# A change to a kernel

A Trainium2 kernel in raw Bass. Each change is traced through the code before it is run; then its result is given, and at the end why.

## The inputs

From the reference program:

~~~python
D_MODEL = 1024
BATCH = 1
SEQ = 256
DEPTH = 2
DEC_BATCH = 8
DEC_SEQ = 4
PAST_LEN = 1024
PAGE_SIZE = 128
N_AB = (DEPTH + 1) // 2
N_C = DEPTH // 2
MLA_HEADS = 8
Q_LORA = 384
KV_LORA = 256
NOPE_DIM = 64
ROPE_DIM = 32
QK_DIM = NOPE_DIM + ROPE_DIM
V_DIM = 64
ROPE_THETA = 10000.0
Q_BLOCK = 128
GLA_HEADS = 4
GLA_DK = 128
GLA_DV = 128
GLA_GATE_RANK = 16
GLA_TAU = 16.0
GLA_CHUNK = 64
S5_GROUP = 16
S5_GROUPS = D_MODEL // S5_GROUP
S5_STATE = 64
DT_MIN = 0.001
DT_MAX = 0.1
D_FF = 4 * D_MODEL
PLE_DIM = 256
EPS = 1e-6
IN_SPLITS = (Q_LORA, KV_LORA, ROPE_DIM, GLA_HEADS * GLA_DK, GLA_HEADS * GLA_DK,
             GLA_HEADS * GLA_DV, GLA_GATE_RANK, GLA_HEADS * GLA_DV)
IN_AB = sum(IN_SPLITS)
MIX_AB = MLA_HEADS * V_DIM + GLA_HEADS * GLA_DV
kernel_name = 'mla_gla_s5_hybrid_step'
~~~

The reference program's inputs, by name, type and shape:

~~~text
x_prompt: float32 [1, 256, 1024]
x_sample: float32 [8, 4, 1024]
cache_ckv: float32 [1, 80, 128, 256]
cache_kpe: float32 [1, 80, 128, 32]
state_gla: float32 [1, 8, 4, 128, 128]
state_s5_re: float32 [1, 8, 64, 64]
state_s5_im: float32 [1, 8, 64, 64]
page_table: int32 [8, 8]
p_prompt: float32 [2, 1, 256, 256]
p_sample: float32 [2, 8, 4, 256]
g_norm_ab: float32 [1, 1024]
w_in_ab: float32 [1, 1024, 2736]
g_qlat: float32 [1, 384]
w_uq: float32 [1, 384, 768]
g_kvlat: float32 [1, 256]
w_ukv: float32 [1, 256, 1024]
g_qh: float32 [1, 96]
g_kh: float32 [1, 96]
w_gla_a2: float32 [1, 16, 512]
b_gla_a: float32 [1, 512]
g_gla_o: float32 [1, 128]
w_out_ab: float32 [1, 1024, 1024]
g_norm_c: float32 [1, 1024]
s5_a_re: float32 [1, 64, 64]
s5_a_im: float32 [1, 64, 64]
s5_log_dt: float32 [1, 64]
s5_b_re: float32 [1, 64, 64, 16]
s5_b_im: float32 [1, 64, 64, 16]
s5_c_re: float32 [1, 64, 16, 64]
s5_c_im: float32 [1, 64, 16, 64]
s5_d: float32 [1, 1024]
w_glu: float32 [1, 1024, 2048]
g_norm_mlp: float32 [2, 1024]
w_up: float32 [2, 1024, 4096]
w_down: float32 [2, 4096, 1024]
g_norm_ple: float32 [2, 1024]
w_ple_gate: float32 [2, 1024, 1024]
w_ple_proj: float32 [2, 256, 1024]
~~~

## The kernel

This version passes the check below. Parts that the changes do not touch are left out, as marked.

~~~python
from contextlib import ExitStack
import numpy as np
import concourse.bass as bass
from concourse import mybir
F32 = mybir.dt.float32
F32R = mybir.dt.float32r
I32 = mybir.dt.int32
ALU = mybir.AluOpType
ACT = mybir.ActivationFunctionType
AX = mybir.AxisListType
P = 128
D, DB = 1024, 8
TP, NS, TS = 256, 8, 4
TN = NS * TS
T = TP + TN
H, NOPE, ROPE, VD = 8, 64, 32, 64
QK = NOPE + ROPE
QB, KB = 3, 2
PAGE, NPG, POOL = 128, 8, 80
NG = NS * NPG // 4
NP = NS * NPG // 2
SLOTS = 34
# ... lines 23 to 28 stand in the diff
JP = TP // TS
EPS = 1e-6
SCALE = float(QK) ** -0.5
RING = 5
WUK = 32 + 256 + 32 + 256
AHEAD = 2
UNIT = 2048
NEG = -1e30
UNITS = (["cq01", "cq2kv0", "kv1x"] + ["gq0", "gq1", "gk0", "gk1", "gv0", "gv1", "gr0", "gr1"]
# ... lines 38 to 40 left out
         + [f"up1_{i}" for i in range(16)] + [f"down1_{i}" for i in range(16)] + ["proj1"] + [f"gate1_{i}" for i in range(4)])
U = {n: i for i, n in enumerate(UNITS)}
SPLITS = [i for i in range(len(UNITS)) if i <= U["gr1"] or U["up0_0"] <= i <= U["up0_15"] or i >= U["glu0"]]
NIN = U["gr1"] + 1
# ... lines 45 to 51 stand in the diff
    for name, n in sizes:
        out[name] = (at, n)
        at += n
    return out, at
CONST, NCONST = lay([("ident", 128), ("tri", 128), ("tri4", 32), ("causal", 384), ("newmask", 32),
                     ("perm", 128), ("cosN", T), ("sinN", T), ("cosC", 256), ("sinC", 256), ("page4", 4),
                     ("seqmask", 8)])
PARAM, NPARAM = lay([("g_ab", 8), ("g_mlp0", 8), ("g_ple0", 8), ("g_mlp1", 8), ("g_ple1", 8),
# ... lines 60 to 68 left out
class Groups:
    def __init__(self):
        self.of = {}
        self.order = {"main": 0, "side": 0}
        self.freed = [0] * 8
    def add(self, name, kind, readers=1, bank=None):
# ... lines 75 to 77 left out
        self.of[name] = (kind, bank, n + 1, self.freed[bank], readers)
        self.order[kind] += 1
        self.freed[bank] += readers
def turns(i):
    return range(3 * i - 3, 3 * i) if 1 <= i <= 4 else range(0)
def plan():
# ... lines 84 to 95 stand in the diff
        for i in range(4):
            main((n, i))
    for u in range(2):
        for tt in range(3):
            main(("gv", u, tt))
# ... lines 101 to 107 stand in the diff
        main(("q", h), 2)
    for h in range(H):
        main(("k", h), 2)
    for h in range(H):
        side(("qss", h))
        side(("qrot", h))
    for tt in range(2):
# ... lines 115 to 143 left out
    for tt in range(1, 3):
# ... lines 145 to 180 left out
    for L in range(2):
# ... lines 182 to 222 left out
def program(nc, ins, outs):
    g = plan()
    ctx = ExitStack()
    with ctx:
        sb = lambda name, n, dt=F32: ctx.enter_context(nc.sbuf_tensor(name, [P, n], dt))
        sem = lambda name: ctx.enter_context(nc.semaphore(name))
        shared = [(f"ring{i}", UNIT) for i in range(RING)] + [("nT", DB * T), ("pT", 2 * T), ("hT", DB * T), ("sq", 4 * T), ("arena", NARENA)]
        with ExitStack() as names:
# ... lines 231 to 235 left out
            split = {n: names.enter_context(nc.sbuf_tensor(f"{n}_split", [P, size], F32R)) for n, size in shared[:-1] + inside}
        with ExitStack() as names:
            inside = [("before", sum(size for _, size in shared[:-1]) + AB["temp"][0])] + [(f"in_hi{i}", UNIT) for i in range(HI[0])] + [("in_nhi", DB * T)]
            assert HI[0] * UNIT <= AB["temp"][1]
            for n, size in inside:
                split[n] = names.enter_context(nc.sbuf_tensor(f"{n}_split", [P, size], F32R))
        with ExitStack() as names:
            inside = [("to_c", sum(size for _, size in shared[:-1]) + S5A["Cre"][0])] + [(f"up_hi{i}", UNIT) for i in range(HI[1])] + [("up_nhi", DB * T), ("up_lo", DB * T)]
            assert HI[1] * UNIT + 2 * DB * T <= S5A["toep"][0] - S5A["Cre"][0]
            for n, size in inside:
                split[n] = names.enter_context(nc.sbuf_tensor(f"{n}_split", [P, size], F32R))
        with ExitStack() as names:
# ... lines 248 to 253 left out
            for n, size in inside:
                split[n] = names.enter_context(nc.sbuf_tensor(f"{n}_split", [P, size], F32R))
        with ExitStack() as names:
# ... lines 257 to 261 left out
            for n, size in inside:
                split[n] = names.enter_context(nc.sbuf_tensor(f"{n}_split", [P, size], F32R))
        whole = {n: sb(n, size) for n, size in shared}
        ring = [whole[f"ring{i}"] for i in range(RING)]
        nT, pT, hT, sq, arena = (whole[n] for n in ("nT", "pT", "hT", "sq", "arena"))
        rs = sb("rs", T)
        const = sb("const", NCONST)
        par = sb("par", NPARAM)
# ... lines 270 to 274 left out
        PS = [ctx.enter_context(nc.psum_tensor(f"ps{i}", [P, 512], F32)) for i in range(8)]
# ... lines 276 to 283 left out
        cst = lambda name, **s: view(const, *CONST[name], **s)
        prm = lambda name, **s: view(par, *PARAM[name], **s)
        bc = lambda ap, shape: ap.broadcast_to(shape)
        by_step = lambda ap: ap.rearrange("p (i j) -> p j i", i=TS)
        h3 = view(hT, 0, DB * T, b=DB, t=T)
        n3 = view(nT, 0, DB * T, b=DB, t=T)
        sq3 = view(sq, 0, 4 * T, b=4, t=T)
        o1024, o96, o128, o1 = (ones[:, i * P:(i + 1) * P] for i in range(4))
        p3 = view(pT, 0, 2 * T, b=2, t=T)
        tA = tmp[:, 0:T]
        tB = tmp[:, T:2 * T]
# ... lines 295 to 304 left out
        gq = ab("gq", h=GH, t=T)
        gk = ab("gk", h=GH, t=T)
        gr = ab("gr", h=GH, t=T)
        gv = ab("gv", t=3, n=512)
# ... lines 309 to 319 left out
        wuk_hi = view(split["sq"], 0, KB * WUK, k=KB, n=WUK)
        wuk_lo = view(split["wuk_lo"], 0, KB * WUK, k=KB, n=WUK)
        pages_hi = view(split["hT"], 0, 2048, s=4, j=2, k=KB, n=PAGE)
        pages_lo = view(split["pages_lo"], 0, 2048, s=4, j=2, k=KB, n=PAGE)
        kpe = ab("kpe", g=NG, k=PAGE)
        qbd = ab("qbd", b=NS, k=4, c=8)
        ga = ab("ga")
        kpen = ab("kpen")
        ctok = ab("ctok")
        snew = ab("snew", b=NS, h=H, t=TS)
# ... lines 330 to 335 stand in the diff
        sq96k = view(arena, kto + 2 * H * T, H * T, h=H, t=T)
        sqlat = view(arena, AB["kh"][0], 5 * T, b=5, t=T)
        vtok = view(arena, kto + 2 * H * T, 1024, t=2, n=512)
        patt = view(arena, kto, 2 * 384, s=2, n=384)
        pTt = view(arena, kto + 768, 2 * 384, s=2, n=384)
        at = kto
# ... lines 342 to 385 left out
        lo_parts = [split[f"ring{i}"] for i in range(RING)]
        in_nhi = view(split["in_nhi"], 0, DB * T, b=DB, t=T)
# ... lines 388 to 398 left out
        def hi_part(v):
            first, slots, name = phase(v)
            if SPLITS[v] == U["proj1"]:
                return split["up1_lo"][:, 0:UNIT]
            slot = (v - first - (SPLITS[v] > U["proj1"])) % slots
            return split[f"{name}{HI_ORDER[slot] if name == 'hi' else slot}"]
# ... lines 405 to 407 left out
        as_whole = lambda ap: ap.bitcast(F32)
# ... lines 409 to 427 left out
        rsi = rs[:, 0:J]
        xt = view(sq, 0, 1024, o=2, r=2, s=SB, b=NS)
        coef = s5("coef")
# ... lines 431 to 449 stand in the diff
        page_in = [sem(f"page_in{i}") for i in range(4)]
        x_in = [sem(f"x_in{i}") for i in range(2)]
        table2_in = sem("table2_in")
# ... lines 453 to 457 left out
        half_pages = NS * NPG // 2
# ... lines 459 to 463 left out
        def result(eng, name):
            kind, bank, n = g.of[name][:3]
            eng.wait_ge(main_ready if kind == "main" else side_ready, n)
            return PS[bank]
        def bank_of(name):
            return evacuated[g.of[name][1]]
        def copied(eng, name, n=None):
            _, bank, _, before, readers = g.of[name]
            eng.wait_ge(evacuated[bank], before + (readers if n is None else n))
        def unit_done(u):
            n = UNITS[u]
            last = {"cq01": "cq1", "cq2kv0": "ckv0", "kv1x": "kpe"}.get(n)
            if last is None:
                if n[:2] in ("gq", "gk", "gr"):
                    last = (n[:2], 2 * int(n[2]) + 1)
                elif n[:2] == "gv":
                    last = ("gv", int(n[2]), 2)
                elif n[:3] == "out":
                    last = ("out", 2 * int(n[3:]) + 1)
                elif n[:2] == "up":
                    last = ("up", int(n[2]), 2 * int(n[4:]) + 1)
                elif n[:4] == "down":
                    last = ("down", int(n[4]), int(n[6:]) // 2)
                elif n[:4] == "proj":
                    last = ("proj", int(n[4]), 7)
                elif n[:4] == "gate":
                    last = ("gate", int(n[4]), 2 * int(n[6:]) + 1)
# ... lines 491 to 496 stand in the diff
        def blocks_of(i, j=None):
            at = 16 * (i // 4) + i % 4
            return slice(at, at + 13, 4) if j is None else slice(at + 8 * j, at + 8 * j + 5, 4)
        def each_block(i, j=None):
            bl = blocks_of(i, j)
            return range(bl.start, bl.stop, bl.step)
        @block.sync
        def _(sp):
# ... lines 505 to 511 stand in the diff
                        sp.wait_ge(main_ready, g.of["ol0"][2])
                    elif u >= RING:
                        sp.wait_ge(main_ready, unit_done(u - RING))
                    sp.dma_start(ring[u % RING][:, :], ins["stream"][u]).then_inc(unit_in[u % RING], 16)
            def page(n):
                return sp.value_load(table2[0:1, n:n + 1], min_val=0, max_val=POOL - 1)
            def page_pairs(lo, hi):
                for p in range(lo, hi):
                    if p >= 4:
                        sp.wait_ge(side_ready, g.of[("kb", p - 4)][2])
                    for j in range(2):
# ... lines 523 to 533 stand in the diff
            copied(sp, ("su", GH - 1, 0))
            copied(sp, ("su", GH - 1, 1))
            value_pages(sp, page, first_pages[1::2], values_first[1])
            value_pages(sp, page, second_pages[1::2], values_second[1])
            sp.wait_ge(side_ready, g.of[("kb", NP - 1)][2])
            sp.dma_start(hT[:, :], ins["x_by_step"]).then_inc(x_again, 16)
            sp.wait_ge(main_ready, g.of["ol0"][2])
            value_pages(sp, page, last_pages[1::2], values_last[1])
            weights(first, len(UNITS))
            for lo, hi in ((0, 2), (2, 4), (4, 6), (6, 7), (7, 8)):
                sp.wait_ge(h_gated, 16 + hi)
                sp.dma_start(outs["y"][:, lo * T:hi * T], hT[:, lo * T:hi * T]).then_inc(y_out, 16)
            sp.wait_ge(y_out, 16 * 5)
        @block.gpsimd
        def _(pool):
            for i, v in enumerate((1.0 / 1024, 1.0 / 96, 1.0 / 128, 1.0)):
                pool.memset(ones[:, i * P:(i + 1) * P], v).then_inc(ones_set, 1)
            pool.memset(eps[:, :], EPS).then_inc(ones_set, 1)
            pool.memset(ga[0:32, :], 1.0).then_inc(ga_one, 1)
            pool.memset(ctok[:, 256:257], 1.0).then_inc(value_ones, 1)
            pool.memset(ab("qbd"), 0.0).then_inc(qbd_zero, 1)
            pool.memset(ab("qpe"), 0.0).then_inc(qbd_zero, 1)
            pool.dma_start(table[0:1, :], ins["table"]).then_inc(table_in, 16)
# ... lines 557 to 566 stand in the diff
            pool.dma_start(pT[:, :], ins["p"][0]).then_inc(p_in0, 16)
            pool.wait_ge(ckvn_ready, 1)
            pool.dma_start(outs["ckv"], ab("ckvn")).then_inc(out_done, 16)
            copied(pool, "kpe")
            pool.dma_start(outs["kpe"], kpen[64:96, :]).then_inc(out_done, 16)
            for p in range(AHEAD):
                pool.wait_ge(page_hi, p + 1)
                pool.tensor_tensor(pages_lo[:, p % 4].rearrange("p j k n -> p (j k n)"), pages[:, p % 4].rearrange("p j k n -> p (j k n)"),
                                   as_whole(pages_hi[:, p % 4].rearrange("p j k n -> p (j k n)")), ALU.subtract).then_inc(first_split, 1)
            pool.wait_ge(main_ready, g.of[("k", H - 1)][2])
            pool.wait_ge(wuk_hi_ready, 2)
            for cols in (slice(32, 288), slice(320, WUK)):
                pool.tensor_tensor(wuk_lo[:, :, cols], wuk[:, :, cols], as_whole(wuk_hi[:, :, cols]), ALU.subtract).then_inc(wuk_split, 1)
# ... lines 580 to 582 left out
            pool.wait_ge(main_ready, g.of[("att", H - 1)][2])
# ... lines 584 to 623 left out
            def link(ins):
                step[0] += 1
                ins.then_inc(pool_step, 1)
                pool.wait_ge(pool_step, step[0])
# ... lines 628 to 667 left out
        def _(pe):
            def bank(name):
                _, b, _, before, _ = g.of[name]
                if before:
                    pe.wait_ge(evacuated[b], before)
                return PS[b]
            def ready(ins, name):
                ins.then_inc(main_ready if g.of[name][0] == "main" else side_ready, 1)
# ... lines 676 to 692 left out
            def sumsq_of_two(k):
                ps = bank(("ss", k))
                pe.wait_ge(squares_added, 3 * LATE.index(k) + 3)
                pe.matmul(ps[:, 0:T], o1024, sq3[:, 0], start=True, stop=False)
                ready(pe.matmul(ps[:, 0:T], o1024, sq3[:, 1], start=False, stop=True), ("ss", k))
            def split_unit(name):
                u = U[name]
                v = SPLITS.index(u)
                pe.wait_ge(unit_split, v + 1)
                return hi_part(v), lo_parts[u % RING]
            def project_split(name, w, col, width, rhs, wait=None, blocks=DB, last=True, first=True):
                ps = bank(name) if first else PS[g.of[name][1]]
                which = range(blocks) if isinstance(blocks, int) else blocks
                wh, wl = (x[:, 0:which.stop * width].rearrange("p (k n) -> p k n", n=width) for x in w)
                for k in which:
                    if wait:
                        wait(k)
                    xh, xl = rhs(k)
                    pe.matmul(ps[:, 0:T], wh[:, k, col:col + P], xh, start=first and k == which[0], stop=False)
                    pe.matmul(ps[:, 0:T], wh[:, k, col:col + P], xl, start=False, stop=False)
                    mm = pe.matmul(ps[:, 0:T], wl[:, k, col:col + P], xh, start=False, stop=last and k == which[-1])
                if last:
                    ready(mm, name)
# ... lines 716 to 718 left out
            in_split = lambda k: (in_nhi[:, k], nlo[:, k])
            def split_wait(k):
                return lambda b: pe.wait_ge(n_split, 8 * k + b + 1)
            def up_first_units(L, rhs, use):
                for last in range(2):
                    for u in range(2):
                        w = split_unit(f"up{L}_{u}")
                        for c in range(2):
                            project_split(("up", L, 2 * u + c), w, P * c, 256, rhs, split_wait(use) if u == c == 0 else None,
                                          blocks=range(7, 8) if last else range(7), first=last == 0, last=last == 1)
                    if not last:
                        sumsq_of_two(1 + 3 * L)
            def project(name, w, col, m, width, rhs, wait=None, base=0, off=0, blocks=DB, last=True, first=True):
                ps = bank(name) if first else PS[g.of[name][1]]
                which = range(blocks) if isinstance(blocks, int) else blocks
                wv = w[:, off:off + which.stop * width].rearrange("p (k n) -> p k n", n=width)
                for k in which:
                    if wait:
                        wait(k)
                    mm = pe.matmul(ps[base:base + m, 0:T], wv[:, k, col:col + m], rhs(k), start=first and k == which[0], stop=last and k == which[-1])
                if last:
                    ready(mm, name)
# ... lines 741 to 769 stand in the diff
                    copied(pe, f"cq{i}" if first == 0 else f"ckv{i}")
                    mm = pe.matmul(ps[:, 0:T], o1, sqlat[:, first + i], start=i == 0, stop=i == n - 1)
                ready(mm, name)
            for n in ("gq", "gk"):
                for u in range(2):
                    w = split_unit(f"{n}{u}")
                    for c in range(2):
                        project_split((n, 2 * u + c), w, P * c, 256, in_split)
            for u in range(2):
                wh, wl = (x[:, 0:2048].rearrange("p (k n) -> p k n", n=256) for x in split_unit(f"gv{u}"))
# ... lines 780 to 845 left out
            ident = cst("ident")
# ... lines 847 to 1088 left out
            def mlp(L):
                if L == 1:
# ... lines 1091 to 1095 left out
                    for i in range(8):
                        for half in range(2):
                            w = split_unit(f"down{L}_{2 * i + half}")
                            project_split(("down", L, i), w, 0, P, lambda k: (a2hi[:, 16 * half + k], a2lo[:, 16 * half + k]),
                                          (lambda k: pe.wait_ge(a_split, 16 * half + k + 1)) if i == 0 else None,
                                          blocks=16, first=half == 0, last=half == 1)
# ... lines 1102 to 1146 left out
            def ple(L):
                if L == 1:
                    wp = split_unit(f"proj{L}")
                    pe.wait_ge(p_split, 1)
                    w = split_unit(f"gate{L}_0")
                    project_split(("proj", L, 0), wp, 0, D, lambda k: (phi[:, k], plo[:, k]), blocks=2)
                    project_split(("gate", L, 0), w, 0, 256, nsplit, split_wait(4), blocks=range(7), last=False)
                    sumsq_of_two(5)
                    project_split(("gate", L, 0), w, 0, 256, nsplit, split_wait(4), blocks=range(7, 8), first=False)
                    for i in range(1, 8):
                        project_split(("proj", L, i), wp, P * i, D, lambda k: (phi[:, k], plo[:, k]), blocks=2)
                        if i and i % 2 == 0:
                            w = split_unit(f"gate{L}_{i // 2}")
                        project_split(("gate", L, i), w, P * (i % 2), 256, nsplit)
                    return
                pe.wait_ge(p_in0, 16)
                wp = unit(f"proj{L}")
                for i in range(8):
                    project(("proj", L, i), wp, P * i, P, D, lambda k: p3[:, k], blocks=2)
                    if i == 0:
# ... lines 1167 to 1173 stand in the diff
                        b_turned(n)
                    if i:
                        sumsq_part(3, i - 1)
                    if i >= 5:
# ... lines 1178 to 1242 left out
        def _(act):
            step = [0]
            def link(ins):
                step[0] += 1
                ins.then_inc(act_step, 1)
                act.wait_ge(act_step, step[0])
            def squares(k):
                for b in range(DB):
                    square(k, b)
            def h_final(k, b):
                if k == 0:
                    act.wait_ge(x_in[b // 4], 16)
                elif k in (1, 2, 5):
                    copied(act, ("out", b) if k == 1 else ("down", k // 3, b))
                else:
                    act.wait_ge(h_gated, 8 * (k - 3) + b + 1)
            def square(k, b):
# ... lines 1260 to 1266 left out
                act.activation(sq3[:, slot], h3[:, b], ACT.Square).then_inc(sq_ready, 1)
            def gained_hi(k, b, gain, to=nhi):
                h_final(k, b)
                act.activation(to[:, b], h3[:, b], ACT.Copy, scale=gain[:, b:b + 1]).then_inc(n_hi, 1)
            def rsqrt(out, name, rows=P, scale=1.0, width=T):
                ps = result(act, name)
                link(act.activation(out, ps[0:rows, 0:width], ACT.Ln, scale=scale, bias=eps[0:rows, :]))
                act.activation(out, out, ACT.Exp, scale=-0.5).then_inc(bank_of(name), 1)
            def table_with_exp_and_ln():
                act.add_instruction(mybir.InstLoadActFuncSet(name=nc.get_next_instruction_name(), act_func_set_id=6, engine=mybir.EngineType.Activation))
            parts = [0]
            def hi_unit(u):
                while parts[0] < len(SPLITS) and SPLITS[parts[0]] <= u:
                    v = parts[0]
                    parts[0] += 1
                    first, slots, _ = phase(v)
                    slots += SPLITS[v] > U["proj1"]
                    act.wait_ge(unit_in[SPLITS[v] % RING], 16 * (SPLITS[v] // RING + 1))
                    if v - slots >= first:
                        act.wait_ge(main_ready, unit_done(SPLITS[v - slots]))
                    act.activation(hi_part(v)[:, :], ring[SPLITS[v] % RING][:, :], ACT.Copy).then_inc(hi_ready, 1)
            def in_ahead(name):
# ... lines 1289 to 1333 stand in the diff
            for cols in (slice(32, 288), slice(320, WUK)):
                act.activation(wuk_hi[:, :, cols], wuk[:, :, cols], ACT.Copy).then_inc(wuk_hi_ready, 1)
            def hi_page(p):
                act.wait_ge(page_in[p % 4], 32 * (p // 4 + 1))
                act.activation(pages_hi[:, p % 4], pages[:, p % 4], ACT.Copy).then_inc(page_hi, 1)
            result(act, ("gr", GH - 1))
            copied(act, "kpe")
            act.activation(sq96k[64:96], bc(kpen[64:96, :].unsqueeze(1), [32, H, T]), ACT.Square).then_inc(kpe_squared, 1)
            for h in range(H):
                ps = result(act, ("q", h))
                act.activation(sq96[0:QK, h], ps[0:QK, 0:T], ACT.Square).then_inc(bank_of(("q", h)), 1)
# ... lines 1345 to 1348 left out
            for h in range(H):
                ps = result(act, ("k", h))
                act.activation(sq96k[0:NOPE, h], ps[0:NOPE, 0:T], ACT.Square).then_inc(bank_of(("k", h)), 1)
# ... lines 1352 to 1389 left out
            for q in range(4):
                cp = act.activation(qabs[:, :, :, 8 * q:8 * q + 8], qa_ps[:, 128 * q:128 * q + 128].rearrange("p (k b c) -> p k b c", k=KB, b=NS), ACT.Copy)
# ... lines 1392 to 1451 left out
            def weights(c):
                copied(act, f"mB{c}")
                act.activation(S[:, :, 4 * c:4 * c + 4], S[:, :, 4 * c:4 * c + 4], ACT.Exp, scale=SCALE).then_inc(p_all, 1)
                new = ab("snew")[0:TN, P * c:P * c + P]
                act.activation(new, new, ACT.Exp, scale=SCALE).then_inc(p_all, 1)
# ... lines 1457 to 1528 left out
            for e in range(5):
                act.wait_ge(c_power, e + 1)
                src = craw if e == 0 else (cur, braw)[e % 2]
                for r, dst in enumerate((Cre, Cim)):
                    for half in range(2):
                        lo = 64 * half
                        act.activation(dst[lo:lo + 64, :, e, 16 * half:16 * half + 16], src[r][lo:lo + 64], ACT.Copy,
                                       scale=1.0 if r == 0 else -1.0).then_inc(c_copied, 1)
# ... lines 1537 to 1623 left out
            act.wait_ge(p_in1, 16)
            act.activation(phi, p3, ACT.Copy).then_inc(p_hi, 1)
# ... lines 1626 to 1634 left out
        def _(dve):
            step = [0]
            V = nc.vector
            def link(ins):
                step[0] += 1
                ins.then_inc(dve_step, 1)
                dve.wait_ge(dve_step, step[0])
            def norm(k, gain):
                copied(dve, ("ss", k))
# ... lines 1644 to 1651 stand in the diff
                    v = parts[0]
                    parts[0] += 1
                    dve.wait_ge(hi_ready, v + 1)
                    slot = SPLITS[v] % RING
                    V.tensor_tensor(lo_parts[slot][:, :], ring[slot][:, :], as_whole(hi_part(v)[:, :]), ALU.subtract).then_inc(unit_split, 1)
            def n_lo(k, b, of=nhi):
                dve.wait_ge(n_hi, 8 * k + b + 1)
                V.tensor_tensor(nlo[:, b], n3[:, b], as_whole(of[:, b]), ALU.subtract).then_inc(n_split, 1)
            def gained_lo(use, b, gain, of=nhi, to=nlo):
                dve.wait_ge(n_hi, 8 * use + b + 1)
                V.scalar_tensor_tensor(to[:, b], h3[:, b], gain[:, b:b + 1], as_whole(of[:, b]), ALU.mult, ALU.subtract).then_inc(n_split, 1)
            def add_squares(k, part):
                at = 3 * LATE.index(k)
                dve.wait_ge(sq_ready, 8 * k + 4 + 2 * part)
# ... lines 1666 to 1697 stand in the diff
                copied(dve, f"cq{i}", 1)
                V.tensor_scalar(cqn[:, i], ps[:, 0:T], prm("g_qlat")[:, i:i + 1], None, ALU.mult).then_inc(bank_of(f"cq{i}"), 1)
            for i in range(2):
                in_ahead(("cq2kv0", "kv1x")[i])
# ... lines 1702 to 1722 stand in the diff
                    V.tensor_scalar(ab("kpe"), ab("kpe"), prm("g_kpe"), None, ALU.mult).then_inc(ckpe_scaled, 1)
# ... lines 1724 to 1731 stand in the diff
            for c in range(4):
                if c >= 2:
                    dve.wait_ge(ckpe_ready, c - 1)
                ps = result(dve, ("krotc", c))
                V.tensor_tensor(krt[:, c % 2], ps[:, :].rearrange("p (b n) -> p b n", b=2), bc(cst("sinC").unsqueeze(1), [P, 2, 256]), ALU.mult).then_inc(bank_of(("krotc", c)), 1)
                link(V.tensor_tensor(kpc[:, c], kpc[:, c], bc(cst("cosC").unsqueeze(1), [P, 2, 256]), ALU.mult))
                copied(dve, ("krotc", c))
                V.tensor_tensor(kpc[:, c], kpc[:, c], krt[:, c % 2], ALU.add).then_inc(ckpe_ready, 1)
            cosN, sinN = cst("cosN")[64:96], cst("sinN")[64:96]
            def turned_queries(h):
                ps = result(dve, ("qrot", h))
                V.tensor_tensor(tA[64:96], ps[64:96, 0:T], sinN, ALU.mult).then_inc(bank_of(("qrot", h)), 1)
# ... lines 1744 to 1746 left out
            for h in range(H):
                ps = result(dve, ("q", h))
                copied(dve, ("q", h), 1)
                V.tensor_scalar(qh[0:QK, h], ps[0:QK, 0:T], prm("g_qh")[0:QK], None, ALU.mult).then_inc(bank_of(("q", h)), 1)
# ... lines 1751 to 1795 left out
            def key_sums(lo, hi):
                ss = ssq.rearrange("p (k b) h -> p k b h", b=NS)
# ... lines 1798 to 1892 left out
            def key_squares(c):
# ... lines 1894 to 1896 left out
                ss = ssq.rearrange("p (k b) h -> p k b h", b=NS)
# ... lines 1898 to 1936 left out
                V.tensor_scalar(diag[:, P * c:P * c + P], cst("ident"), stat[:, c:c + 1], None, ALU.mult).then_inc(diag_ready, 1)
# ... lines 1938 to 2095 left out
            V.tensor_tensor(diag_d[0:32], bc(cst("ident")[0:32, 0:32].unsqueeze(1), [32, SB, 32]), bc(cf(13)[0:32].unsqueeze(2), [32, SB, 32]),
                            ALU.mult).then_inc(d_ready, 1)
# ... lines 2098 to 2171 left out
            def lo_half(i, half):
                v = SPLITS.index(U[f"glu{i}"])
                slot, cols = U[f"glu{i}"] % RING, slice(UNIT // 2 * half, UNIT // 2 * half + UNIT // 2)
                dve.wait_ge(hi_ready, v + 1)
                V.tensor_tensor(lo_parts[slot][:, cols], ring[slot][:, cols], as_whole(hi_part(v)[:, cols]), ALU.subtract).then_inc(unit_split if half else glu_first, 1)
# ... lines 2177 to 2229 left out
def constants():
    c = np.zeros((P, NCONST), np.float32)
    def put(name, rows, a):
        at, n = CONST[name]
# ... lines 2234 to 2243 left out
    half = ROPE // 2
# ... lines 2245 to 2263 left out
def arrays(a):
    a = {k: np.asarray(v) for k, v in a.items()}
    f = np.float32
    def blocks(w):
# ... lines 2268 to 2274 left out
    at = np.cumsum([0, 384, 256, 32, 512, 512, 512, 16, 512])
    cq, ckv, kpe, gq, gk, gv, ga, gr = (win[:, at[i]:at[i + 1]] for i in range(8))
    third = blocks(np.concatenate([ckv[:, P:], kpe, ga, np.zeros((D, 2 * P - P - 48), f)], 1))
    stream = [blocks(cq[:, 0:256]), blocks(np.concatenate([cq[:, 256:], ckv[:, :P]], 1)),
# ... lines 2279 to 2294 left out
    par = np.zeros((P, NPARAM), f)
# ... lines 2296 to 2340 left out
def kernel(**inputs):
# ... lines 2342 to 2345 left out
    ins = {k: nc.dram_tensor(f"in_{k}", v.shape, mybir.dt.from_np(v.dtype), kind="ExternalInput").ap() for k, v in data.items()}
# ... lines 2347 to 2352 left out
    y, ckv, kpe = tokens(got["y"], DB).reshape(TS, J, D).transpose(1, 0, 2).reshape(T, D), tokens(got["ckv"], KB), got["kpe"].T
# ... lines 2354 to 2360 left out
~~~

## The check

Each version is built for the chip and then run in the instruction-level simulator with its race detector on. The run must end, and the outputs must be finite and agree with the reference within bounds. A version can fail by a data race, a semaphore race, a deadlock, NaN or inf, wrong values, a read of memory that it has not written, or a refusal by the build. The simulator fills memory that was never written with NaN and refuses most reads of bytes that still belong to an earlier tile.

## Change 1, to the kernel above

~~~diff
--- before.py
+++ after.py
@@ -23,6 +23,7 @@
 EARLY = 21
 GH, GD, GC = 4, 128, 64
 NCH = TP // GC
+POOL_GROUPS = 10
 FB = 32
 SB = 32
 J = TP // TS + NS
@@ -45,7 +46,7 @@
 NUP = 16
 NGLU = 8
 HI = (3, 3, 3, 4)
-LATE = (1, 2, 4, 5)
+LATE = (0, 1, 2, 4, 5)
 HI_ORDER = (1, 3, 2, 0)
 def lay(sizes):
     at, out = 0, {}
@@ -84,12 +85,13 @@
     g = Groups()
     side = lambda name, r=1: g.add(name, "side", r)
     main = lambda name, r=1: g.add(name, "main", r)
-    side(("ss", 0))
+    side(("ss", 0), 2)
     for n in ("cq0", "cq1", "cq2"):
         main(n, 2)
     main("ckv0", 2)
     main("ckv1", 2)
     main("kpe", 2)
+    side("rsT")
     side("cqss")
     side("ckvss")
     for n in ("gq", "gk"):
@@ -101,7 +103,7 @@
     for i in range(4):
         if i == 3:
             main("kpss")
-        main(("gr", i), 2)
+        main(("gr", i))
     for c in range(4):
         main(("krotc", c))
     for h in range(H):
@@ -330,6 +332,7 @@
         kpss = ab("kpss")
         lin = ab("lin")
         stat = ab("stat")
+        rs_tokens = stat[:, 48:51]
         kto, pgo, So = AB["temp"][0], AB["pages"][0], AB["S"][0]
         sq96 = view(arena, kto, H * T, h=H, t=T)
         r96 = view(arena, kto + H * T, H * T, h=H, t=T)
@@ -431,19 +434,19 @@
         cf = lambda i: coef[:, 32 * i:32 * (i + 1)]
         def sems(names):
             return [sem(n) for n in names.split()]
-        (const_in, params_in, w_in, lin_in, p_in0, p_in1, kpe_in, table_in, wukT_in, s5raw_in, x0_in, out_done) = sems("const_in params_in w_in lin_in p_in0 p_in1 kpe_in table_in wukT_in s5raw_in x0_in  out_done")
+        (const_in, params_in, w_in, lin_in, p_in0, p_in1, kpe_in, kpe_more_in, table_in, wukT_in, s5raw_in, x0_in, out_done) = sems("const_in params_in w_in lin_in p_in0 p_in1 kpe_in kpe_more_in table_in wukT_in s5raw_in x0_in  out_done")
         main_ready, side_ready, sumsq_step, atto_half = sems("main_ready side_ready sumsq_step atto_half")
         dve_step, act_step = sems("dve_step act_step")
         (ones_set, gr_gate, ga_one, value_ones, qbd_zero, s5_zero, toep_zero, sq_ready, n_ready, cqn_ready, ckvn_ready, kpeg_ready, kpe_squared, kper_ready, qh_ready, kh_ready,
          qbd_ready, qpe_ready, negmax_ready, p_exp, p_ready, softplus_ready, lg_ready, diff_ready, decay_ready, gla_ready,
          vmask_ready, gmix_ready, ckpe_squared, ckpe_scaled, ckpe_ready, m_ready, diag_ready, p_all, states_ready, ksum_ready, ssq_ready, kfactor_ready,
          gate_exp, h_gated, s5_exp, s5_sin, s5_lambda, s5_angle, b_power, c_power, b_copied, c_copied, pow_done, x_start, scan_ready,
-         hi_ready, unit_split, n_hi, n_split, a_hi, a_split, p_hi, p_split, gate_ready, pool_step, rotation_ready, turned_back, d_ready, x_ready, samples_in, wfin_ready, x_again, glu_first, squares_added, a_squared, first_squares, first_half, q_hi, q_placed, wuk_hi_ready, wuk_split, page_hi, page_split, first_split) = sems(
+         hi_ready, unit_split, n_hi, n_split, a_hi, a_split, p_hi, p_split, gate_ready, pool_step, rotation_ready, turned_back, d_ready, x_ready, samples_in, wfin_ready, x_again, glu_first, squares_added, a_squared, first_hi, piece_split, first_in, latent_sum, latent_factor, gate_scaled, q_hi, q_placed, wuk_hi_ready, wuk_split, page_hi, page_split, first_split) = sems(
             "ones_set gr_gate ga_one value_ones qbd_zero s5_zero toep_zero sq_ready n_ready cqn_ready ckvn_ready kpeg_ready kpe_squared kper_ready qh_ready kh_ready "
             "qbd_ready qpe_ready negmax_ready p_exp p_ready softplus_ready lg_ready diff_ready decay_ready gla_ready "
             "vmask_ready gmix_ready ckpe_squared ckpe_scaled ckpe_ready m_ready diag_ready p_all states_ready ksum_ready ssq_ready kfactor_ready "
             "gate_exp h_gated s5_exp s5_sin s5_lambda s5_angle b_power c_power b_copied c_copied pow_done x_start scan_ready "
-            "hi_ready unit_split n_hi n_split a_hi a_split p_hi p_split gate_ready pool_step rotation_ready turned_back d_ready x_ready samples_in wfin_ready x_again glu_first squares_added a_squared first_squares first_half q_hi q_placed wuk_hi_ready wuk_split page_hi page_split first_split")
+            "hi_ready unit_split n_hi n_split a_hi a_split p_hi p_split gate_ready pool_step rotation_ready turned_back d_ready x_ready samples_in wfin_ready x_again glu_first squares_added a_squared first_hi piece_split first_in latent_sum latent_factor gate_scaled q_hi q_placed wuk_hi_ready wuk_split page_hi page_split first_split")
         unit_in = [sem(f"unit_in{i}") for i in range(RING)]
         s0_in = [sem(f"s0_in{i}") for i in range(2)]
         s0_out = [sem(f"s0_out{i}") for i in range(2)]
@@ -491,6 +494,9 @@
                 else:
                     last = ("glu_g", int(n[3:]))
             return g.of[last][2]
+        def kpe_pages(eng, page, i, done):
+            for j in range(4):
+                eng.dma_start(kpe[32 * j:32 * j + 32, i, :], ins["kpeT"][bass.ds(page(4 * i + j), 1)].rearrange("o p k -> (o p) k")).then_inc(done, 16)
         def value_pages(eng, page, which, done):
             for n in which:
                 eng.dma_start(value_page(n)[:, 0:256], ins["ckv"][bass.ds(page(n), 1)].rearrange("o p n -> (o p) n")).then_inc(done, 16)
@@ -505,7 +511,10 @@
             half = DB * T // 2
             for i in range(2):
                 sp.dma_start(hT[:, half * i:half * i + half], ins["x"][:, half * i:half * i + half]).then_inc(x_in[i], 16)
-            sp.dma_start(par[:, :], ins["param"]).then_inc(params_in, 16)
+                if i == 0:
+                    sp.dma_start(par[:, :], ins["param"]).then_inc(params_in, 16)
+                lo = UNIT // 2 * i
+                sp.dma_start(ring[0][:, lo:lo + UNIT // 2], ins["stream"][0][:, lo:lo + UNIT // 2]).then_inc(unit_in[0] if i else first_in, 16)
             def weights(lo, hi):
                 for u in range(lo, hi):
                     if U["out2"] <= u <= U["up0_0"]:
@@ -523,11 +532,14 @@
                         sp.dma_start(pages[:, p % 4, j].rearrange("p k n -> p (k n)"),
                                      ins["ckvT"][bass.ds(page(2 * p + j), 1)].rearrange("o p n -> (o p) n")).then_inc(page_in[p % 4], 16)
             first = U["out2"]
-            weights(0, RING)
+            weights(1, RING)
             sp.dma_start(const[:, :], ins["const"]).then_inc(const_in, 16)
             sp.dma_start(table2[0:1, :], ins["table"]).then_inc(table2_in, 16)
-            weights(RING, first)
             sp.wait_ge(table2_in, 16)
+            for u in range(RING, first):
+                weights(u, u + 1)
+                if POOL_GROUPS <= u + POOL_GROUPS - RING < NG:
+                    kpe_pages(sp, page, u + POOL_GROUPS - RING, kpe_more_in)
             sp.wait_ge(main_ready, g.of[("gr", GH - 1)][2])
             page_pairs(0, NP)
             sp.wait_ge(gmix_ready, GH)
@@ -557,10 +569,8 @@
             pool.wait_ge(table_in, 16)
             def page(n):
                 return pool.value_load(table[0:1, n:n + 1], min_val=0, max_val=POOL - 1)
-            for i in range(NG):
-                for j in range(4):
-                    pg = page(4 * i + j)
-                    pool.dma_start(kpe[32 * j:32 * j + 32, i, :], ins["kpeT"][bass.ds(pg, 1)].rearrange("o p k -> (o p) k")).then_inc(kpe_in, 16)
+            for i in range(POOL_GROUPS):
+                kpe_pages(pool, page, i, kpe_in)
             pool.dma_start(arena[:, 0:AB["cqn"][0]], ins["wu"]).then_inc(w_in, 16)
             pool.dma_start(arena[:, So + 1024:So + 2048], ins["wukT"]).then_inc(wukT_in, 16)
             pool.dma_start(lin[0:17, :], ins["lin"]).then_inc(lin_in, 16)
@@ -741,29 +751,28 @@
             nk = lambda k: n3[:, k]
             def norm_wait(k):
                 return lambda b: pe.wait_ge(n_ready, 4 * k + b + 1)
-            pe.wait_ge(ones_set, 4)
-            ps = bank(("ss", 0))
-            for i in range(DB // 2):
-                pe.wait_ge(first_squares, i + 1)
-                mm = pe.matmul(ps[:, 0:T], o1024, n3[:, 2 * i], start=i == 0, stop=i == DB // 2 - 1)
-            ready(mm, ("ss", 0))
-            first_units = [(hi_part(v), lo_parts[v]) for v in range(2)]
-            pe.wait_ge(first_half, 1)
+            first_unit = hi_part(0), lo_parts[0]
             for k in range(DB):
-                if k == DB // 2:
-                    pe.wait_ge(unit_split, 1)
+                if k % 2 == 0:
+                    pe.wait_ge(piece_split if k < 6 else unit_split, k // 2 + 1 if k < 6 else 1)
                 split_wait(0)(k)
                 for c in range(2):
-                    project_split(f"cq{c}", first_units[0], P * c, 256, in_split, blocks=range(k, k + 1), first=k == 0, last=k == DB - 1)
-            w = first_units[1]
-            pe.wait_ge(first_half, 2)
-            project_split("cq2", w, 0, 256, in_split, blocks=range(DB // 2), last=False)
-            pe.wait_ge(unit_split, 2)
-            project_split("cq2", w, 0, 256, in_split, blocks=range(DB // 2, DB), first=False)
+                    project_split(f"cq{c}", first_unit, P * c, 256, in_split, blocks=range(k, k + 1), first=k == 0, last=k == DB - 1)
+            w = split_unit("cq2kv0")
+            project_split("cq2", w, 0, 256, in_split)
+            pe.wait_ge(ones_set, 4)
+            sumsq_of_two(0)
             project_split("ckv0", w, P, 256, in_split)
             w = split_unit("kv1x")
             project_split("ckv1", w, 0, 256, in_split)
             project_split("kpe", w, P, 256, in_split)
+            pe.wait_ge(const_in, 16)
+            ps = bank("rsT")
+            copied(pe, ("ss", 0), 1)
+            for tt in range(3):
+                lo = P * tt if tt < 2 else T - P
+                mm = pe.transpose(ps[:, P * tt:P * tt + P], rs[:, lo:lo + P], cst("ident"))
+            ready(mm, "rsT")
             for name, first, n in (("cqss", 0, QB), ("ckvss", QB, KB)):
                 ps = bank(name)
                 for i in range(n):
@@ -1167,7 +1176,7 @@
                         sumsq_of_two(2)
                     if i % 2 == 0:
                         w = unit(f"gate{L}_{i // 2}")
-                    project(("gate", L, i), w, P * (i % 2), P, 256, nk, norm_wait(2 + 3 * L) if i == 0 else None)
+                    project(("gate", L, i), w, P * (i % 2), P, 256, nk, norm_wait(0) if i == 0 else None)
                     if i == 0:
                         lag_products(4)
                     for n in turns(i):
@@ -1289,45 +1298,40 @@
                 hi_unit(min(U[name] + 2, NIN - 1))
             table_with_exp_and_ln()
             act.wait_ge(ones_set, 5)
-            for b in range(DB):
-                h_final(0, b)
-                act.activation(n3[:, b], h3[:, b], ACT.Square).then_inc(sq_ready, 1)
-            hi_unit(0)
+            act.wait_ge(params_in, 16)
+            piece = UNIT // 4
+            for half in range(2):
+                for b in range(4 * half, 4 * half + 4):
+                    gained_hi(0, b, prm("g_ab"), in_nhi)
+                act.wait_ge(unit_in[0] if half else first_in, 16)
+                for n in range(2 * half, 2 * half + 2):
+                    at = piece * n
+                    act.activation(hi_part(0)[:, at:at + piece], ring[0][:, at:at + piece], ACT.Copy).then_inc(hi_ready if n == 3 else first_hi, 1)
+            parts[0] = 1
+            hi_unit(1)
+            squares(0)
             rsqrt(rs[:, :], ("ss", 0))
-            act.wait_ge(unit_in[1], 16)
-            for b in range(DB):
-                act.wait_ge(n_ready, b + 1)
-                act.activation(in_nhi[:, b], n3[:, b], ACT.Copy).then_inc(n_hi, 1)
-                if b >= 4:
-                    at = UNIT // 4 * (b - 4)
-                    cp = act.activation(hi_part(1)[:, at:at + UNIT // 4], ring[1][:, at:at + UNIT // 4], ACT.Copy)
-            cp.then_inc(hi_ready, 1)
-            parts[0] = 2
             for i, n in enumerate(("cq0", "cq1", "cq2", "ckv0", "ckv1")):
                 in_ahead(("cq01", "cq01", "cq2kv0", "cq2kv0", "kv1x")[i])
                 ps = result(act, n)
                 act.activation(sqlat[:, i], ps[:, 0:T], ACT.Square).then_inc(bank_of(n), 1)
-            ps = result(act, "kpe")
-            act.activation(kpen[64:96, :], ps[0:32, 0:T], ACT.Copy).then_inc(bank_of("kpe"), 1)
-            act.wait_ge(ga_one, 1)
-            act.activation(ga[0:16, :], ps[32:48, 0:T], ACT.Copy).then_inc(bank_of("kpe"), 1)
-            rsqrt(tA, "cqss", scale=1.0 / (QB * P))
-            rsqrt(tB, "ckvss", scale=1.0 / (KB * P))
-            for i in range(GH):
-                in_ahead(f"gq{i // 2}")
-                ps = result(act, ("gq", i))
-                act.activation(gq[:, i], ps[:, 0:T], ACT.Copy, scale=float(GD) ** -0.5).then_inc(bank_of(("gq", i)), 1)
+            for n, t in enumerate((tA, tB)):
+                act.wait_ge(latent_sum, n + 1)
+                link(act.activation(t, t, ACT.Ln))
+                act.activation(t, t, ACT.Exp, scale=-0.5).then_inc(latent_factor, 1)
+            in_ahead("gq0")
+            in_ahead("gq1")
             in_ahead("gk0")
             in_ahead("gk1")
             in_ahead("gv0")
             for i in range(GH):
                 in_ahead("gv1")
                 if i == 0:
-                    act.wait_ge(kpe_in, 16 * NS * NPG)
+                    act.wait_ge(kpe_in, 16 * 4 * POOL_GROUPS)
+                    act.wait_ge(kpe_more_in, 16 * 4 * (NG - POOL_GROUPS))
                     act.activation(kpesq.rearrange("p g k -> p (g k)"), ab("kpe"), ACT.Square).then_inc(ckpe_squared, 1)
-                ps = result(act, ("gr", i))
-                act.activation(gr[:, i], ps[:, 0:T], ACT.Exp, scale=-1.0).then_inc(bank_of(("gr", i)), 1)
-                copied(act, ("gr", i), 1)
+                copied(act, ("gr", i))
+                link(act.activation(gr[:, i], (tA, tB)[i % 2], ACT.Exp, scale=-1.0))
                 link(act.activation(gr[:, i], gr[:, i], ACT.Ln, bias=1.0))
                 act.activation(gr[:, i], gr[:, i], ACT.Exp, scale=-1.0).then_inc(gr_gate, 1)
             act.wait_ge(w_in, 16)
@@ -1644,8 +1648,6 @@
                 for b in range(DB):
                     V.scalar_tensor_tensor(n3[:, b], h3[:, b], gain[:, b:b + 1], rs[:, :], ALU.mult, ALU.mult).then_inc(n_ready, 1)
             dve.wait_ge(params_in, 16)
-            for i in range(2):
-                dve.wait_ge(x_in[i], 16)
             parts = [0]
             def lo_unit(u):
                 while parts[0] < len(SPLITS) and SPLITS[parts[0]] <= u:
@@ -1666,32 +1668,20 @@
                 if part:
                     dve.wait_ge(squares_added, at + part)
                 V.tensor_tensor(sq[:, 0:2 * T], sq[:, 0:2 * T], sq[:, 2 * T:4 * T], ALU.add).then_inc(squares_added, 1)
-            def lo_half(v, half):
-                if half == 0:
-                    dve.wait_ge(hi_ready, v + 1)
-                at = UNIT // 2 * half
-                lo = V.tensor_tensor(lo_parts[v][:, at:at + UNIT // 2], ring[v][:, at:at + UNIT // 2], as_whole(hi_part(v)[:, at:at + UNIT // 2]), ALU.subtract)
-                lo.then_inc(unit_split if half else first_half, 1)
-            def first_norm():
-                copied(dve, ("ss", 0))
-                gain = prm("g_ab")
-                for b in range(DB + 1):
-                    if b < DB:
-                        V.scalar_tensor_tensor(n3[:, b], h3[:, b], gain[:, b:b + 1], rs[:, :], ALU.mult, ALU.mult).then_inc(n_ready, 1)
-                    if b:
-                        n_lo(0, b - 1, in_nhi)
-                    if b == 2:
-                        lo_half(0, 1)
             def in_ahead(name):
                 lo_unit(min(U[name] + 2, NIN - 1))
-            for i in range(DB // 2):
-                dve.wait_ge(sq_ready, 2 * i + 2)
-                V.tensor_tensor(n3[:, 2 * i], n3[:, 2 * i], n3[:, 2 * i + 1], ALU.add).then_inc(first_squares, 1)
-            lo_half(0, 0)
-            first_norm()
-            lo_half(1, 0)
-            lo_half(1, 1)
-            parts[0] = 2
+            piece = UNIT // 4
+            for half in range(2):
+                for b in range(4 * half, 4 * half + 4):
+                    gained_lo(0, b, prm("g_ab"), in_nhi)
+                for n in range(2 * half, 2 * half + 2):
+                    at = piece * n
+                    dve.wait_ge(hi_ready if n == 3 else first_hi, 1 if n == 3 else n + 1)
+                    V.tensor_tensor(lo_parts[0][:, at:at + piece], ring[0][:, at:at + piece], as_whole(hi_part(0)[:, at:at + piece]), ALU.subtract).then_inc(unit_split if n == 3 else piece_split, 1)
+            parts[0] = 1
+            lo_unit(1)
+            for part in range(3):
+                add_squares(0, part)
             for i in range(3):
                 in_ahead(("cq01", "cq01", "cq2kv0")[i])
                 ps = result(dve, f"cq{i}")
@@ -1702,21 +1692,38 @@
                 ps = result(dve, f"ckv{i}")
                 copied(dve, f"ckv{i}", 1)
                 V.tensor_scalar(ckvn[:, i], ps[:, 0:T], prm("g_kvlat")[:, i:i + 1], None, ALU.mult).then_inc(bank_of(f"ckv{i}"), 1)
+            copied(dve, ("ss", 0), 1)
+            least = sq3[:, 2]
+            link(V.tensor_scalar(least, PS[g.of[("ss", 0)][1]][:, 0:T], EPS, EPS, ALU.add, ALU.mult).then_inc(bank_of(("ss", 0)), 1))
+            ps = result(dve, "kpe")
+            V.tensor_tensor(kpen[64:96, :], ps[0:32, 0:T], rs[0:32, :], ALU.mult).then_inc(bank_of("kpe"), 1)
+            dve.wait_ge(ga_one, 1)
+            V.tensor_tensor(ga[0:16, :], ps[32:48, 0:T], rs[32:48, :], ALU.mult).then_inc(bank_of("kpe"), 1)
+            ps = result(dve, "rsT")
+            V.tensor_copy(rs_tokens, ps[:, 0:3 * P].rearrange("p (t n) -> p t n", t=3)[:, :, 0]).then_inc(bank_of("rsT"), 1)
+            for name, n, t in (("cqss", QB, tA), ("ckvss", KB, tB)):
+                ps = result(dve, name)
+                V.scalar_tensor_tensor(t, ps[:, 0:T], 1.0 / (n * P), least, ALU.mult, ALU.add).then_inc(latent_sum, 1)
             for name, n, x, done in (("cqss", QB, cqn, cqn_ready), ("ckvss", KB, ckvn, ckvn_ready)):
-                copied(dve, name)
+                dve.wait_ge(latent_factor, 1 if n == QB else 2)
                 V.tensor_tensor(x, x, bc((tA if n == QB else tB).unsqueeze(1), [P, n, T]), ALU.mult).then_inc(done, 1)
-            in_ahead("gq0")
-            in_ahead("gq1")
+            for i in range(GH):
+                in_ahead(f"gq{i // 2}")
+                ps = result(dve, ("gq", i))
+                V.scalar_tensor_tensor(gq[:, i], ps[:, 0:T], float(GD) ** -0.5, rs[:, :], ALU.mult, ALU.mult).then_inc(bank_of(("gq", i)), 1)
             for i in range(GH):
                 in_ahead(f"gk{i // 2}")
                 ps = result(dve, ("gk", i))
-                V.tensor_copy(gk[:, i], ps[:, 0:T]).then_inc(bank_of(("gk", i)), 1)
+                V.tensor_tensor(gk[:, i], ps[:, 0:T], rs[:, :], ALU.mult).then_inc(bank_of(("gk", i)), 1)
             for u in range(2):
                 for tt in range(3):
                     in_ahead(f"gv{u}")
                     m, lo = (P, 0) if tt < 2 else (TN, P - TN)
                     ps = result(dve, ("gv", u, tt))
-                    V.tensor_copy(gv[0:m, tt, 256 * u:256 * u + 256], ps[lo:lo + m, 0:256]).then_inc(bank_of(("gv", u, tt)), 1)
+                    V.tensor_scalar(gv[0:m, tt, 256 * u:256 * u + 256], ps[lo:lo + m, 0:256], rs_tokens[lo:lo + m, tt:tt + 1], None, ALU.mult).then_inc(bank_of(("gv", u, tt)), 1)
+            def gate_of(i):
+                dve.wait_ge(gr_gate, i + 1)
+                V.tensor_tensor(gr[:, i], gr[:, i], (tA, tB)[i % 2], ALU.mult).then_inc(gate_scaled, 1)
             for i in range(GH):
                 if i == 3:
                     dve.wait_ge(ckpe_squared, 1)
@@ -1724,8 +1731,10 @@
                     ps = result(dve, "kpss")
                     V.tensor_copy(kpss.rearrange("p (h j b) -> p h j b", h=2, j=4), ps[:, 0:64].rearrange("p (b h j) -> p h j b", b=NS, h=2)).then_inc(bank_of("kpss"), 1)
                 ps = result(dve, ("gr", i))
-                dve.wait_ge(gr_gate, i + 1)
-                V.tensor_tensor(gr[:, i], gr[:, i], ps[:, 0:T], ALU.mult).then_inc(bank_of(("gr", i)), 1)
+                V.tensor_tensor((tA, tB)[i % 2], ps[:, 0:T], rs[:, :], ALU.mult).then_inc(bank_of(("gr", i)), 1)
+                if i:
+                    gate_of(i - 1)
+            gate_of(GH - 1)
             dve.wait_ge(const_in, 16)
             dve.wait_ge(ckpe_scaled, 1)
             kpc = ab("kpe", c=4, b=2, n=256)
~~~

### Trace

1. The hunks, in order:
- `POOL_GROUPS = 10`. `LATE` gains 0, shifting `squares_added` counts by 3.
- `plan()`: `("ss", 0)` has two readers, side group `rsT` is new, `("gr", i)` has one reader. `side("cqss")` and `side("ckvss")` are context lines with the default `r=1`.
- `rs_tokens = stat[:, 48:51]`. New semaphores `kpe_more_in`, `first_hi`, `piece_split`, `first_in`, `latent_sum`, `latent_factor`, `gate_scaled`.
- SP: unit 0 arrives in halves; `kpeT` groups 10 to 15 move to SP. Pool keeps groups 0 to 9.
- PE: unit 0 is used in quarters, `sumsq_of_two(0)` comes after cq2, and `rsT` transposes are added. The gate wait becomes `norm_wait(0)`.
- ACT: splits un-normalised `x * g_ab`, squares into `sq`, computes latent factors from `tA`/`tB`; kpe and gq evacuation leaves ACT.
- DVE: `gained_lo`, piece splitting, `add_squares(0, ...)`, scaling by `rs`, latent sums, gate scaling.

2. Unit 0 pieces. Can a wait miss? SP increments `first_in` by 16 for columns 0 to 1023 and `unit_in[0]` by 16 for 1024 to 2047. ACT waits for each before pieces 0,1 and 2,3. `first_hi` reaches 1, 2, 3 and piece 3 gives `hi_ready` 1. DVE waits for 1, 2, 3, then `hi_ready` 1. PE waits at k=0, 2, 4 for `piece_split` 1, 2, 3 and at k=6 for `unit_split` 1. A piece is 512 columns, which is two 256-wide blocks. Unit 5 later brings `unit_in[0]` to 32. These counts close.

3. Squares. ACT runs `hi_unit(1)` (`hi_ready` 2) before `squares(0)`; DVE runs `lo_unit(1)`, then waits `sq_ready` 4, 6, 8. `sumsq_of_two(0)` waits for `3 * 0 + 3 = 3`. The slot wait inside `square` is left out. DVE `add_squares` needs nothing PE does later, so no cycle shows. `least = sq3[:, 2]` is written after `copied(dve, ("ss", 0), 1)`, so after the last addition; PE read only slots 0 and 1.

4. `("ss", 0)` readers. ACT increments its bank in `rsqrt`; DVE waits for `before + 1`, then increments as second reader. PE waits for the same `before + 1` before transposing `rs`. Two readers, two increments: this closes. The instruction also carries a `dve_step` increment through `link`; the printed lines do not show whether two increments are refused.

5. `rsT`. Three transposes fill 384 of 512 columns, in windows starting at 0, 128 and 160. For `tt=2`, rows 96 to 127 hold tokens 256 to 287, matching `ps[lo:lo + m]` with lo=96. The copy increments `bank_of("rsT")` once for one reader. The later `latent_factor` wait follows DVE instructions behind that copy, and the Trainium skill states the VectorE queue is strict FIFO. The size of `stat` is left out.

6. Algebra of the latent factor. With raw c and mean square m of c, the old result was c·rs·(m·rs² + eps)^-1/2, which equals c·(m + eps·(ms + eps))^-1/2. `least` is `(ms + EPS) * EPS`, and the sum adds `ps / (n * P)`. The values agree. `gq`, `gk`, `gv`, `gr`, `kpen` and `ga` each receive `rs`.

7. Evacuation counts of the latent sums. Who increments `bank_of("cqss")`? Before, `rsqrt(tA, "cqss", ...)` ended in `.then_inc(bank_of(name), 1)`, and likewise for `ckvss`. Both calls are removed. Now DVE reads the PSUM by
`V.scalar_tensor_tensor(t, ps[:, 0:T], 1.0 / (n * P), least, ALU.mult, ALU.add).then_inc(latent_sum, 1)`.
ACT then works on `t` in SBUF and increments `act_step` and `latent_factor`. The following DVE multiply increments `cqn_ready` or `ckvn_ready`. No printed line increments `evacuated` for these two groups.
The plan still books one reader for each: `side = lambda name, r=1`, and `self.freed[bank] += readers`. So each bank used by cqss and ckvss holds one increment fewer than booked.

8. Does a later wait need it? `bank(name)` does `pe.wait_ge(evacuated[b], before)`, with `before` the booked total. Side groups `("qss", h)` and `("qrot", h)` for 8 heads follow, then many more, while there are only eight PSUM banks in all, so the banks must be reused. The exact bank rule is left out. Let `before = B` at the next group in the cqss bank: only B-1 increments can come from the earlier groups, and that group's own readers wait on `result`, which needs its PE work first. PE therefore blocks for ever. No surplus offsets it: `ss0` has 2 of 2, `kpe` 2 of 2 (both on DVE), `rsT` 1 of 1 and each `gr` 1 of 1.

9. Remaining places. `kpe`: Pool gives 10·4·16 = 640 and SP gives u=5..10, six groups, 24·16 = 384; ACT waits for exactly those. Unit 10 waits for `unit_done(5)`, the gk1 group, which does not need `kpe`. The gates alternate `tA`/`tB`: t[i%2] is rewritten at i+2 only after `gate_of(i)` has waited for `gr_gate` i+1, so ACT has read it. `n_ready` loses its first 8 increments, and `norm_wait(0)` replaces the old offset of 8. `gate_scaled` has no printed waiter; the gate's consumers are left out.

10. Weighing. The missing `evacuated` increments for `cqss` and `ckvss` hold on every schedule and stop PE at the first reuse of either bank. The double increment on one instruction and the size of `stat` are only possible build faults. The forecast is a deadlock, with PE waiting on `evacuated` and the other engines on PE.

Verdict before the run: it deadlocks (chance of passing: 4 in 100).

### Result

The version was refused by the build.

~~~text
AssertionError: I-11285: 2 semaphore updates (evacuated4, dve_step) on one instruction; bass accepts 1. The compiler would reject dve_step. Put dve_step on a later instruction.
  line 2357, in kernel: program(nc, ins, outs)
  line 1638, in program: @block.vector
  line 1697, in _: link(V.tensor_scalar(least, PS[g.of[("ss", 0)][1]][:, 0:T], EPS, EPS, ALU.add, ALU.mult).then_inc(bank_of(("ss", 0)), 1))
  line 1644, in link: ins.then_inc(dve_step, 1)
~~~

## Trying a fix

Step 4 noticed the pair but left the refusal open: `least` carries `evacuated4` from its own `then_inc` and `dve_step` from `link`, and a compute instruction such as this one takes one update. The repair must keep the reader's count and still order `least` before its use; `copied(dve, ("ss", 0))` waits on that count. Step 7's missing increments for `cqss` and `ckvss` remain: moving their update from `latent_sum` to the bank serves ACT and PE alike. The same slip, an unwaited Vector result, shows at `rsT` and `gate_scaled`. `tA` and `tB` are also rewritten with no wait on the multiplies in `gate_of` that read them, whereas the `krotc` loop waits on `ckpe_ready` before reusing `krt`.

~~~diff
--- before.py
+++ after.py
@@ -1316,6 +1316,6 @@
                 ps = result(act, n)
                 act.activation(sqlat[:, i], ps[:, 0:T], ACT.Square).then_inc(bank_of(n), 1)
-            for n, t in enumerate((tA, tB)):
-                act.wait_ge(latent_sum, n + 1)
+            for name, t in (("cqss", tA), ("ckvss", tB)):
+                copied(act, name)
                 link(act.activation(t, t, ACT.Ln))
                 act.activation(t, t, ACT.Exp, scale=-0.5).then_inc(latent_factor, 1)
@@ -1695,5 +1695,6 @@
             copied(dve, ("ss", 0), 1)
             least = sq3[:, 2]
-            link(V.tensor_scalar(least, PS[g.of[("ss", 0)][1]][:, 0:T], EPS, EPS, ALU.add, ALU.mult).then_inc(bank_of(("ss", 0)), 1))
+            V.tensor_scalar(least, PS[g.of[("ss", 0)][1]][:, 0:T], EPS, EPS, ALU.add, ALU.mult).then_inc(bank_of(("ss", 0)), 1)
+            copied(dve, ("ss", 0))
             ps = result(dve, "kpe")
             V.tensor_tensor(kpen[64:96, :], ps[0:32, 0:T], rs[0:32, :], ALU.mult).then_inc(bank_of("kpe"), 1)
@@ -1702,7 +1703,8 @@
             ps = result(dve, "rsT")
             V.tensor_copy(rs_tokens, ps[:, 0:3 * P].rearrange("p (t n) -> p t n", t=3)[:, :, 0]).then_inc(bank_of("rsT"), 1)
+            copied(dve, "rsT")
             for name, n, t in (("cqss", QB, tA), ("ckvss", KB, tB)):
                 ps = result(dve, name)
-                V.scalar_tensor_tensor(t, ps[:, 0:T], 1.0 / (n * P), least, ALU.mult, ALU.add).then_inc(latent_sum, 1)
+                V.scalar_tensor_tensor(t, ps[:, 0:T], 1.0 / (n * P), least, ALU.mult, ALU.add).then_inc(bank_of(name), 1)
             for name, n, x, done in (("cqss", QB, cqn, cqn_ready), ("ckvss", KB, ckvn, ckvn_ready)):
                 dve.wait_ge(latent_factor, 1 if n == QB else 2)
@@ -1732,8 +1734,13 @@
                     V.tensor_copy(kpss.rearrange("p (h j b) -> p h j b", h=2, j=4), ps[:, 0:64].rearrange("p (b h j) -> p h j b", b=NS, h=2)).then_inc(bank_of("kpss"), 1)
                 ps = result(dve, ("gr", i))
+                if i < 2:
+                    dve.wait_ge((cqn_ready, ckvn_ready)[i], 1)
+                else:
+                    dve.wait_ge(gate_scaled, i - 1)
                 V.tensor_tensor((tA, tB)[i % 2], ps[:, 0:T], rs[:, :], ALU.mult).then_inc(bank_of(("gr", i)), 1)
                 if i:
                     gate_of(i - 1)
             gate_of(GH - 1)
+            dve.wait_ge(gate_scaled, GH)
             dve.wait_ge(const_in, 16)
             dve.wait_ge(ckpe_scaled, 1)
~~~

Each patched instruction now carries one update, and `cqss` and `ckvss` return the one reader that `plan()` books, so PE can reuse their banks. ACT waits on the same counts. Every new Vector wait counts instructions already issued by Vector or releases that ACT has already made, so no cycle appears. The remaining risk lies in left-out lines: the size of `stat`, the slot wait in `square`, and the consumers of `gr`. A pass is somewhat more likely than not. Chance of passing: 66 in 100.

The patched version passed the check.

The run confirms the refusal is gone and the whole version passes; it was not run on a chip. The patch cures the fault and keeps the change. No hunk was tested alone. `copied(dve, "rsT")` may be extra: `rsT` was not "unwaited", since `dve.wait_ge(latent_factor, ...)` already stands before `rs_tokens` is read. The last `gate_scaled` wait guesses at left-out consumers. `latent_sum` is left without a printed use.

## Why change 1 failed

The message itself gives the rule that decides the case: a compute instruction such as this one carries one semaphore update. Before the change, `rsqrt` kept to it by linking the `Ln` and putting the bank's update on the `Exp` after it.

Dropping `link` alone would meet that rule, but it takes away Vector's own wait for `least`, which the `scalar_tensor_tensor` reads on the same engine. By the Trainium skill the drain does not make such a read safe, while a semaphore or one intervening Vector instruction removed the stale read it measured. Three Vector instructions stand between here (the writes of `kpen`, `ga` and `rs_tokens`), and no run shows whether the check would accept them without a wait. The patch waits with `copied(dve, ("ss", 0))`.

The missing releases of `cqss` and `ckvss` are a separate fault, which the build never reached: each reader that `plan()` books owes one increment of its bank.

On a chip. The build refuses this version, so no program exists and nothing reaches a chip.

The trace in hindsight. Step 4 met the deciding line and let it go: "the printed lines do not show whether two increments are refused." Step 10 then ranked it below the deadlock. Both increments are printed, one on the `least` line and one in `link`. Every other printed `link(...)` call wraps an instruction without a `.then_inc`. That pattern was a hint; the rule itself comes from the message. A build refusal also precedes any hang, so it had to be settled first.

Steps 7 and 8 found a real defect by the printed counts: one reader booked, none incremented, for `cqss` and `ckvss`. It was masked; the deadlock was not run. The patched version does not have it.

Step 9 closed the `tA`/`tB` reuse with `gr_gate`, which covers ACT's read. It did not cover the Vector read in `gate_of(i - 2)` before the rewrite; the patched version adds `dve.wait_ge(gate_scaled, i - 1)` there, and no run shows whether the check needs it. Step 9 also said that `gate_scaled` had no printed waiter without asking what that waiter should order.

To carry over. When a raw Bass change wraps an instruction in a helper that adds its own `then_inc`, count the updates on that instruction before any run-time reasoning: the message says one is accepted. If the wrapper goes, check what still orders the write before its same-engine read.
